# A change to a kernel

A Trainium2 kernel in Tile. Each change is traced through the code before it is run; then its result is given, and at the end why.

## The inputs

From the reference program:

~~~python
D_MODEL = 1024
BATCH = 1
SEQ = 256
DEPTH = 2
ATTN_HEADS = 16
HEAD_DIM = 64
ATTN_WIDTH = ATTN_HEADS * HEAD_DIM
IDX_HEADS = 8
IDX_DIM = 64
IDX_SCALE = (IDX_HEADS ** -0.5) * (IDX_DIM ** -0.5)
TOPK_MAX = 256
Q_BLOCK = 128
ROPE_THETA = 10000.0
D_INNER = 2 * D_MODEL
SSM_HEAD_DIM = 64
SSM_HEADS = D_INNER // SSM_HEAD_DIM
SSM_GROUPS = 4
HEADS_PER_GROUP = SSM_HEADS // SSM_GROUPS
D_STATE = 128
SSM_CONV = 4
SSM_CHUNK = 256
XBC_WIDTH = D_INNER + 2 * SSM_GROUPS * D_STATE
D_FF = 2816
FFN_CONV = 3
EPS = 1e-6
SPLITS = (ATTN_WIDTH, ATTN_WIDTH, ATTN_WIDTH, IDX_HEADS * IDX_DIM, IDX_DIM, IDX_HEADS,
          D_INNER, XBC_WIDTH, SSM_HEADS, D_MODEL, D_MODEL)
IN_WIDTH = sum(SPLITS)
SPLIT_POINTS = tuple(int(v) for v in np.cumsum(SPLITS)[:-1])
DEPTH_2 = 1
N_HEADS = D_MODEL // HEAD_DIM
N_MOBA = N_HEADS // 4
N_FOX = (N_HEADS - N_MOBA) // 2
N_DIL = N_HEADS - N_MOBA - N_FOX
N_ALIBI = N_MOBA + N_DIL
MOBA_BLOCK = 256
MOBA_TOPK = 3
MOBA_QCHUNK = 32
def setup_inputs(seed=0):
    out = dict(first_inputs(seed))
    for name, value in second_inputs(seed + 1).items():
        if name != "x":
            out[name + "_2"] = value
    return out
def setup_inputs(seed=0):
    import zlib
    import numpy as np
    out = dict(_drawn_inputs(seed))
    spreads = {}
    factors = {'q_norm_g': 7.449,
     'k_norm_g': 7.283,
     'ssm_conv_b': 8.0,
     'd_skip': 3.242,
     'ffn_conv_b': 8.0,
     'attn_norm_2': 2.978,
     'q_gain_2': 6.313,
     'k_gain_2': 6.254,
     'out_gain_2': 4.468,
     'mlp_norm_2': 3.542}
    for name, (base, spread) in spreads.items():
        noise = np.random.default_rng([zlib.crc32(name.encode()), seed]).standard_normal(out[name].shape)
        drawn = base * np.exp(spread * noise) if base else spread * noise
        out[name] = __import__('jax').numpy.asarray(drawn.astype(out[name].dtype))
    for name, factor in factors.items():
        out[name] = (out[name] * factor).astype(out[name].dtype)
    return out
~~~

## The kernel

This version passes the check below. Parts that the changes do not touch are left out, as marked.

~~~python
from contextlib import ExitStack
import numpy as np
import concourse.bass as bass
import concourse.tile as tile
from concourse import mybir
from concourse._compat import with_exitstack
F32 = mybir.dt.float32
F32R = mybir.dt.float32r
I32 = mybir.dt.int32
AF = mybir.ActivationFunctionType
OP = mybir.AluOpType
AX = mybir.AxisListType
P = 128
T = 256
TS = T + 2
D = 1024
KD = 8
# ... lines 18 to 26 left out
WB = 4
# ... lines 28 to 32 left out
N_FOX = 6
# ... lines 34 to 42 left out
def block_stack(ctx: ExitStack, tc: tile.TileContext, A, out, dbg=None):
    nc = tc.nc
    pool = ctx.enter_context(tc.tile_pool(name="sb", bufs=1))
    psum = ctx.enter_context(tc.tile_pool(name="ps", bufs=1, space=bass.MemoryType.PSUM))
    def sb(shape, tag, dtype=F32, bufs=1):
# ... lines 48 to 53 stand in the diff
    def show(name, ap):
        if dbg is not None and name in dbg:
            nc.gpsimd.dma_start(dbg[name], ap)
    def bc(ap, shape):
        return ap.broadcast_to(list(shape))
    kc = sb([P, 704], "kc")
    nc.sync.dma_start(kc, A["consts"])
    ident = kc[:, 0:128]
    tri_ones = kc[:, 128:384]
# ... lines 63 to 68 left out
    rows = sb([P, 390], "rows")
# ... lines 70 to 72 left out
    def constants():
        nc.sync.dma_start(rows, A["rows"].partition_broadcast(P))
        nc.sync.dma_start(par[1], A["par1"])
        nc.sync.dma_start(par2, A["par2"])
        V.tensor_copy(identr, ident)
        V.tensor_copy(onehotr, onehot)
        for o, lo in ((0, 0), (P, P), (T, 0)):
            V.tensor_scalar(maskr[:, o:o + P], tri_ones[:, lo:lo + P], -1.0, -NEG, op0=OP.add, op1=OP.mult)
# ... lines 81 to 86 left out
    def log1p_exp(u, shape, tag):
        a = sb(shape, tag + "a")
        z = sb(shape, tag + "z")
        q = sb(shape, tag + "q")
        V.scalar_tensor_tensor(a, u, -1.0, u, op0=OP.mult, op1=OP.max)
        S.activation(a, a, AF.Exp, scale=-1.0)
        V.tensor_scalar(z, a, 2.0, None, op0=OP.add)
        V.reciprocal(z, z)
        V.tensor_tensor(z, a, z, op=OP.mult)
        V.tensor_tensor(a, z, z, op=OP.mult)
        V.tensor_scalar(q, a, 1.0 / 15, None, op0=OP.mult)
        for k in (13, 11, 9, 7, 5, 3):
            V.scalar_tensor_tensor(q, q, 1.0 / k, a, op0=OP.add, op1=OP.mult)
        V.scalar_tensor_tensor(q, q, 1.0, z, op0=OP.add, op1=OP.mult)
        return q
# ... lines 102 to 121 left out
        V.tensor_scalar(half, ang, 0.5, None, op0=OP.mult)
        V.tensor_tensor(x2, half, half, op=OP.mult)
# ... lines 124 to 131 left out
        V.scalar_tensor_tensor(ps_, ps_, 1.0, half, op0=OP.add, op1=OP.mult)
# ... lines 133 to 137 left out
        V.scalar_tensor_tensor(sin, pc_, 1.0, ps_, op0=OP.add, op1=OP.mult)
        V.tensor_scalar(sin, sin, 2.0, None, op0=OP.mult)
        V.tensor_tensor(cos, ps_, ps_, op=OP.mult)
# ... lines 141 to 144 left out
    def rope_tables(g, scale, tag):
        cos, sin = trig["cos"], trig["sin"]
        ct = sb([P, 2, 64], tag + "c")
        st = sb([P, 2, 64], tag + "s")
        for t in range(2):
            if g is None:
                V.tensor_copy(ct[:, t, 0:32], cos[:, t])
                V.tensor_copy(ct[:, t, 32:64], cos[:, t])
                V.tensor_scalar(st[:, t, 0:32], sin[:, t], -1.0, None, op0=OP.mult)
                V.tensor_copy(st[:, t, 32:64], sin[:, t])
            else:
                V.scalar_tensor_tensor(ct[:, t, 0:32], cos[:, t], scale, g[:, 0:32], op0=OP.mult, op1=OP.mult)
                V.scalar_tensor_tensor(ct[:, t, 32:64], cos[:, t], scale, g[:, 32:64], op0=OP.mult, op1=OP.mult)
                V.scalar_tensor_tensor(st[:, t, 0:32], sin[:, t], -scale, g[:, 32:64], op0=OP.mult, op1=OP.mult)
                V.scalar_tensor_tensor(st[:, t, 32:64], sin[:, t], scale, g[:, 0:32], op0=OP.mult, op1=OP.mult)
        return ct, st
# ... lines 161 to 163 left out
    S.activation(ctmp, cact, AF.Tanh, scale=0.5)
    V.scalar_tensor_tensor(cact, ctmp, 1.0, cact, op0=OP.add, op1=OP.mult)
    class Stream:
        def __init__(self, ap):
            self.ap, self.at = ap, 0
        def load(self, n):
            raw = sb([P, 2048], "raw", bufs=RAW)
            nc.sync.dma_start(raw[:, 0:n], self.ap[:, self.at:self.at + n])
            self.at += n
            return raw
    def split(raw, n):
        wh = sb([P, 1024], "wh", F32R, WB)
        wl = sb([P, 1024], "wl", F32R, WB)
        S.copy(wh[:, 0:n], raw)
        V.tensor_tensor(wl[:, 0:n], raw, wh[:, 0:n].bitcast(F32), op=OP.subtract)
        return wh, wl
    def split_act(src, hi, lo):
        S.copy(hi, src)
        V.tensor_tensor(lo, src, hi.bitcast(F32), op=OP.subtract)
    def cm(ws, n_tiles, kt_n, xh, xl, evac):
        total, at = n_tiles * kt_n, 0
        acc = None
        while at < total:
            nb = min(16, total - at)
            raw = ws.load(nb * 128)
            for h0 in range(0, nb, 8):
                hb = min(8, nb - h0)
                wh, wl = split(raw[:, h0 * 128:(h0 + hb) * 128], hb * 128)
# ... lines 192 to 198 stand in the diff
                    TE.matmul(acc, wl[:, w], xh(k), start=False, stop=k == kt_n - 1)
                    if k == kt_n - 1:
                        evac(n, acc)
                    at += 1
                yield
    def tm(ws, width, xh, xl, evac):
        raw = ws.load(8 * width)
        acc = ps_mm()[:, 0:2 * width].rearrange("p (t n) -> p t n", t=2)
        for hf in range(2):
            wh, wl = split(raw[:, hf * 4 * width:(hf + 1) * 4 * width], 4 * width)
            for t in range(2):
                tk = slice(t * P, t * P + P)
                for j in range(4):
                    k = hf * 4 + j
                    w = slice(j * width, (j + 1) * width)
                    TE.matmul(acc[:, t], xh(k)[:, tk], wh[:, w], start=k == 0 and t == 0, stop=False)
                    TE.matmul(acc[:, t], xl(k)[:, tk], wh[:, w], start=False, stop=False)
                    TE.matmul(acc[:, t], xh(k)[:, tk], wl[:, w], start=False, stop=k == 7 and t == 1)
            if hf == 1:
                evac(acc)
            yield
    def first(ws, items, xh, xl, evacs):
# ... lines 221 to 227 stand in the diff
                m = min(part, per - k1)
                wh, wl = split(raw[:, k1 * total:(k1 + m) * total], m * total)
                for j in range(m):
                    k = k0 + k1 + j
                    o = j * total
                    for a, it in zip(acc, items):
                        w = slice(o, o + it[1])
                        o += it[1]
                        if it[0] == "c":
                            c = slice(0, it[2])
                            TE.matmul(a[0:it[1], c], wh[:, w], xh(k)[:, c], start=k == 0, stop=False)
                            TE.matmul(a[0:it[1], c], wh[:, w], xl(k)[:, c], start=False, stop=False)
                            TE.matmul(a[0:it[1], c], wl[:, w], xh(k)[:, c], start=False, stop=k == KD - 1)
                            continue
                        for t in range(2):
                            tk = slice(t * P, t * P + P)
                            b = a[:, t * it[1]:(t + 1) * it[1]]
                            TE.matmul(b, xh(k)[:, tk], wh[:, w], start=k == 0 and t == 0, stop=False)
                            TE.matmul(b, xl(k)[:, tk], wh[:, w], start=False, stop=False)
                            TE.matmul(b, xh(k)[:, tk], wl[:, w], start=False, stop=k == KD - 1 and t == 1)
                yield
        for a, it, ev in zip(acc, items, evacs):
            ev(a[0:it[1]] if it[0] == "c" else a[:, 0:2 * it[1]].rearrange("p (t n) -> p t n", t=2))
    def weave(dense, side):
        dense = list(dense)
        n = sum(d[1] for d in dense)
        done = at = 0
        for g, _ in dense:
            for _ in g:
                done += 1
                while at < len(side) and at * n < done * len(side):
                    side[at]()
                    at += 1
                background()
# ... lines 262 to 275 stand in the diff
            ada_work.pop(0)()
    mods = [sb([P, 48], f"mod{l}") for l in range(2)]
    gains = [sb([P, 16], f"gain{l}") for l in range(2)]
    def pcol(l, name):
        a, b = PC[name]
        return par[l][:, a:b]
    def ada_steps(l, tags=None):
        ws = Stream(A[f"ada{l}"])
        mod, gain = mods[l], gains[l]
        def step(i):
            def f():
                raw = sb([P, 2, 1024], tags[i], bufs=1) if tags else sb([P, 2, 1024], "raw", bufs=RAW)
                nc.sync.dma_start(raw.rearrange("p a b -> p (a b)"), ws.ap[:, i * 2048:(i + 1) * 2048])
# ... lines 289 to 298 left out
                s = slice(2 * i, 2 * i + 2)
# ... lines 300 to 306 left out
    class Norm:
        def __init__(self, n, inv_n, keep=False):
            self.n, self.inv_n, self.seen, self.keep = n, inv_n, 0, keep
        def add(self, x):
            self.seen += 1
            sq = sb([P, T], "nacc" if self.seen == 1 else "t1k", bufs=2 if self.seen == 1 else 9)
# ... lines 313 to 337 left out
    class Normed:
        def __init__(self):
            self.h = sb([P, KD, T], "H0", F32R)
            self.l = sb([P, KD, T], "H1", F32R)
        def add(self, k, rows, gain, shift):
            a = sb([P, T], "t1k", bufs=9)
            V.scalar_tensor_tensor(a, xT[:, k], gain[:, k:k + 1], rows, op0=OP.mult, op1=OP.mult)
# ... lines 345 to 350 left out
        def all(self, rows, gain, shift):
            for k in range(KD):
                self.add(k, rows, gain, shift)
        def parts(self):
            return (lambda k: self.h[:, k]), (lambda k: self.l[:, k])
    class Scaled(Normed):
        def __init__(self, tags):
            self.h = sb([P, KD, TS], tags[0], F32R)
            self.l = sb([P, KD, TS], tags[1], F32R)
        def add(self, k, gain, shift):
# ... lines 361 to 364 left out
            if shift is not None:
                c = bc(shift[:, k:k + 1], [P, 2])
                V.tensor_copy(h[:, T:TS], c)
                V.tensor_tensor(l[:, T:TS], c, h[:, T:TS].bitcast(F32), op=OP.subtract)
    def behind(rows, shifted, ev, n):
        def f(acc):
            u = sb([P, T], "t1k", bufs=9)
            V.tensor_tensor(u, acc[:, 0:T], rows, op=OP.mult)
            if shifted:
                b = sb([P, 1], "sft", bufs=4)
                V.tensor_copy(b, acc[:, T:T + 1])
                S.activation(u, u, AF.Identity, bias=b)
# ... lines 377 to 391 stand in the diff
        t1 = res.rearrange("p t (h d) -> p t h d", d=HD)
        t2 = sb([P, 2, 256], "rp2", bufs=2)[:, :, 0:w].rearrange("p t (h d) -> p t h d", d=HD)
        def tab(x, lo, hi):
            return bc(x[:, :, lo:hi].unsqueeze(2), [P, 2, nh, hi - lo])
        V.tensor_tensor(t1, a4, tab(ct, 0, 64), op=OP.mult)
        V.tensor_tensor(t2[:, :, :, 0:32], a4[:, :, :, 32:64], tab(st, 0, 32), op=OP.mult)
        V.tensor_tensor(t2[:, :, :, 32:64], a4[:, :, :, 0:32], tab(st, 32, 64), op=OP.mult)
        G.tensor_tensor(t1, t1, t2, op=OP.add)
    def head_rstd(acc, nh, tok=None):
# ... lines 401 to 411 left out
        if tok is not None:
            V.tensor_tensor(y.rearrange("p (t h) -> p t h", t=2), y.rearrange("p (t h) -> p t h", t=2),
                            bc(tok.unsqueeze(2), [P, 2, nh]), op=OP.mult)
        return y
    def by_head(dst, src, r, nh):
        V.tensor_tensor(dst.rearrange("p t (h d) -> p t h d", d=HD),
                        src.rearrange("p t (h d) -> p t h d", d=HD),
                        bc(r.rearrange("p (t h) -> p t h", t=2).unsqueeze(3), [P, 2, nh, HD]), op=OP.mult)
    def softmax_steps(p, qt, kt, v, logits, o_evac):
        st = {}
        def scores():
# ... lines 423 to 425 left out
            for j in range(2):
                sc = ps_sd()
                hp = slice(j * HD, (j + 1) * HD)
                TE.matmul(sc[:, 0:P], qt[hp, 0:P], kt[hp, 0:P], start=True, stop=True)
                TE.matmul(sc[:, P:384], qt[hp, P:T], kt[hp, 0:T], start=True, stop=True)
                for t in range(2):
                    o, w = SPAN[t]
                    c = slice(2 * t + j, 2 * t + j + 1)
                    logits(p, t, j, sc[:, o:o + w], pr[:, j, o:o + w], nm[:, c], sm[:, c])
            rs = sb([P, 4], "rsm", bufs=3)
            V.reciprocal(rs, sm)
            for t in range(2):
                o, w = SPAN[t]
# ... lines 439 to 445 stand in the diff
            pb = ps_sd()
            for j in range(2):
                TE.transpose(pa[:, j * P:(j + 1) * P], pr[:, j, 0:P], ident)
            for i in range(2):
                for j in range(2):
                    TE.transpose(pb[:, (i * 2 + j) * P:(i * 2 + j + 1) * P],
# ... lines 452 to 457 stand in the diff
                rows_ = slice(j * HD, (j + 1) * HD)
                hc = slice(h * HD, (h + 1) * HD)
                TE.matmul(po[rows_, 0:P], v[:, 0, hc], pts[:, 0, j], start=True, stop=True)
# ... lines 461 to 467 stand in the diff
    def hi_tiles(n, tags):
        return [sb([P, T], f"Q{i}", F32R) for i in range(16)] + lo_tiles(n - 16, tags)
    def first_layer(l, norm, scaled):
        ws = Stream(A[f"w{l}"])
        mod, gain = mods[l], gains[l]
        rw = rows[:, l * 192:(l + 1) * 192]
        g1h = sb([P, 8], "g1h")
        nd = Normed()
        hh, hl = nd.parts()
        oa = None
        def ev_ga(n, acc):
            nonlocal oa
            if oa is None:
                oa = sb([P, KD, T], "O")
            S.activation(oa[:, n], acc, AF.Tanh, scale=0.5)
        if scaled is None:
            steps = ada_steps(0, ["S0", "S1", "M", "O", "B2", "B3", "S0", "S1"])
            g = first(ws, [("c", P, T)] * 4, hh, hl, [lambda acc, n=n: ev_ga(n, acc[:, 0:T]) for n in range(4)])
            for k in range(KD):
                steps[k]()
                nd.add(k, norm.rows, gain[:, 0:8], mod[:, 0:8])
                if k % 2 == 1:
                    next(g)
            run(g)
            constants()
            rotary()
        else:
            g = first(ws, [("c", P, TS)] * 4, *scaled.parts(),
                      [behind(norm.rows, True, ev_ga, n) for n in range(4)])
            for _ in range(4):
# ... lines 498 to 503 stand in the diff
        V.tensor_scalar(cbh, pcol(l, "conv_b"), 0.5, None, op0=OP.mult)
        qc, qs_ = rope_tables(rw[:, 64:128], -0.125, "rq")
        kc_, ks_ = rope_tables(rw[:, 128:192], 1.0, "rk")
        ic, is_ = rope_tables(None, 1.0, "ri")
        qk = [sb([P, T], f"Q{i}") for i in range(16)]
# ... lines 509 to 516 left out
            def f(acc):
                r = sb([P, 2, 256], "rp1", bufs=2)
                rope(acc, 4, ic, is_, r)
                transpose_heads(r, lambda p: iqt[:, 2 * i + p], 2)
            return f
        def ev_misc(acc):
# ... lines 523 to 527 left out
            V.tensor_tensor(dtu, acc[:, :, 72:104], bc(rw[:, 0:32].unsqueeze(1), [P, 2, 32]), op=OP.add)
        qr = [None] * 4
        def ev_q(i):
            def f(acc):
                qr[i] = head_rstd(acc, 4)
                x = sb([P, 2, 256], "rp1", bufs=2)
                rope(acc, 4, qc, qs_, x)
                transpose_heads(x, lambda p: qk[2 * i + p], 2)
            return f
        def ev_k(i):
            def f(acc):
                r = head_rstd(acc, 4)
                x = sb([P, 2, 256], "rp1", bufs=2)
                rope(acc, 4, kc_, ks_, x)
                by_head(x, x, r, 4)
                transpose_heads(x, lambda p: qk[8 + 2 * i + p], 2)
            return f
        def ev_v(i):
            def f(acc):
                S.copy(v[:, :, i * 256:(i + 1) * 256], acc)
            return f
# ... lines 549 to 551 left out
        def group(i):
            for ev in (ev_q(i), ev_k(i), ev_v(i)):
                yield from tm(ws, 256, hh, hl, ev)
        run(group(0))
        work = [b3[:, 1920:2048], b3[:, 1664:1920]]
        def index_scores(h):
            def f():
                r = slice(h % 2 * HD, (h % 2 + 1) * HD)
                sc = ps_sd()
                TE.matmul(sc[:, 0:P], iqt[r, h // 2, 0:P], ikt[r, 0:P], start=True, stop=True)
                TE.matmul(sc[:, P:384], iqt[r, h // 2, P:T], ikt[r, 0:T], start=True, stop=True)
                rl = sb([P, 384], "rp2", bufs=2)
                S.activation(rl, sc[:, 0:384], AF.Relu)
                for t in range(2):
                    o, w = SPAN[t]
                    prev = cneg[:, T - w:T] if h == 0 else work[t]
                    V.scalar_tensor_tensor(work[t], rl[:, o:o + w], iw[:, t, h:h + 1], prev,
                                           op0=OP.mult, op1=OP.add)
            return f
        def keep(t):
            def f():
                o, w = SPAN[t]
                for _ in range(N_KEEP // 8):
                    m8 = sb([P, 8], "m8", bufs=2)
                    V.max(m8, work[t])
                    V.match_replace(work[t], m8, work[t], TAKEN)
                V.tensor_scalar(work[t], work[t], -2e38, -NEG, op0=OP.is_gt, op1=OP.mult)
                V.tensor_tensor(amask[:, o:o + w], work[t], cneg[:, T - w:T], op=OP.subtract)
# ... lines 580 to 583 left out
        def o_evac(p, po):
# ... lines 585 to 587 left out
        def logits(p, t, j, sc, dst, nm, sm):
            o, w = SPAN[t]
            h4 = 2 * p % 4 + j
            V.tensor_tensor_reduce(dst, sc, amask[:, o:o + w], qr[p // 2][:, 4 * t + h4:4 * t + h4 + 1], 3e38,
                                   op0=OP.add, op1=OP.min, accum_out=nm)
            S.activation(dst, dst, AF.Exp, scale=-1.0, bias=nm, accum_out=sm)
# ... lines 594 to 596 left out
        bcm = sb([P, KD, T], "M")
        def ev_xbc(n, acc):
            ch = n + 16 if n < 8 else n - 8
            dst = bcm[:, n] if n < 8 else xs[ch // 8][:, ch % 8]
            c = sb([P, T], "t1k", bufs=9)
# ... lines 602 to 605 left out
            th = sb([P, T], "t1k", bufs=9)
# ... lines 607 to 609 left out
            th = sb([P, T], "t1k", bufs=9)
# ... lines 611 to 614 left out
        weave([(group(i), 6) for i in range(1, 4)] + [(cm(ws, 24, 8, hh, hl, ev_xbc), 24)], side)
# ... lines 616 to 618 left out
        yh = []
        yl = []
        core = {}
        def steps_dt():
# ... lines 623 to 632 left out
            pc = ps_sd()
            TE.matmul(pc[0:64, 0:T], a2[:, 0].rearrange("p a b -> p (a b)"), tri_ones, start=True, stop=False)
            TE.matmul(pc[0:64, P:T], a2[:, 1].rearrange("p a b -> p (a b)"), tri_ones[:, 0:P], start=False, stop=True)
            csf = sb([64, T], "csf")
# ... lines 637 to 641 left out
            pn = ps_sd()
            for t in range(2):
                TE.transpose(pn[:, t * 32:(t + 1) * 32], csf[0:32, t * P:(t + 1) * P], ident[0:32, 0:32])
            ncs = sb([P, 2, 32], "ncs")
# ... lines 646 to 648 left out
            def f():
                pcb = ps_sd()
                TE.matmul(pcb[:, 0:T], bcm[:, g, 0:P], bcm[:, 4 + g], start=True, stop=True)
                TE.matmul(pcb[:, T:384], bcm[:, g, P:T], bcm[:, 4 + g, P:T], start=True, stop=True)
                cb = sb([P, 384], "rp1", bufs=2)
                S.copy(cb, pcb[:, 0:384])
                xd = sb([P, 2, 512], "PT", bufs=2)
                for t in range(2):
                    px = ps_sd()
                    for j in range(4):
                        c = 4 * g + j
                        TE.transpose(px[:, j * P:(j + 1) * P], xs[c // 8][:, c % 8, t * P:(t + 1) * P], ident)
                    V.tensor_tensor(xd[:, t].rearrange("p (h d) -> p h d", d=HD),
                                    px.rearrange("p (h d) -> p h d", d=HD),
                                    bc(core["dt"][:, t, 8 * g:8 * g + 8].unsqueeze(2), [P, 8, HD]), op=OP.mult)
                core.update(cb=cb, xd=xd)
            return f
        def pair(c):
            def f():
                py = ps_sd()
                for j in range(2):
                    h = 2 * c + j
                    pd = ps_sd()
                    TE.matmul(pd[:, 0:384], bc(onehotr[:, h:h + 1], [64, P]), core["cs2"], start=True, stop=False)
                    TE.matmul(pd[:, 0:384], identr, maskr, start=False, stop=True)
                    e = sb([P, 384], "rp2", bufs=2)
                    S.activation(e[:, 0:T], pd[:, 0:T], AF.Exp, bias=core["ncs"][:, 0, h:h + 1])
                    S.activation(e[:, T:384], pd[:, T:384], AF.Exp, bias=core["ncs"][:, 1, h:h + 1])
                    w = e
                    V.tensor_tensor(w, e, core["cb"], op=OP.mult)
                    r = slice(j * HD, (j + 1) * HD)
                    hc = slice((h % 8) * HD, (h % 8 + 1) * HD)
                    TE.matmul(py[r, 0:T], core["xd"][:, 0, hc], w[:, 0:T], start=True, stop=False)
                    TE.matmul(py[r, P:T], core["xd"][:, 1, hc], w[:, T:384], start=False, stop=True)
                x = xs[c // 8][:, c % 8]
                V.scalar_tensor_tensor(x, x, pcol(l, "d_skip")[:, c:c + 1], py[:, 0:T], op0=OP.mult, op1=OP.add)
            return f
        def group_end(g):
            def f():
                tiles = [xs[c // 8][:, c % 8] for c in range(4 * g, 4 * g + 4)]
                nm = Norm(4, 0.25 / 512)
                for x in tiles:
                    nm.add(x)
                pb = nm.rows
                if g % 2 == 0:
                    yl.append(sb([P, KD, T], ("B2", "B3")[g // 2], F32R))
                for c in range(4 * g, 4 * g + 4):
                    x = xs[c // 8][:, c % 8]
                    V.scalar_tensor_tensor(x, x, gs[:, c:c + 1], pb, op0=OP.mult, op1=OP.mult)
                    yh.append(sb([P, T], f"Q{c}", F32R))
                    split_act(x, yh[c], yl[c // 8][:, c % 8])
# ... lines 700 to 710 left out
        for g in range(2):
            side += [group_start(g)] + [pair(c) for c in range(4 * g, 4 * g + 4)]
# ... lines 713 to 716 left out
        weave([(cm(ws, 4, 8, hh, hl, lambda n, acc: ev_ga(4 + n, acc)), 4),
               (cm(ws, 8, 8, lambda k: ath[k], lambda k: atl[k], ev_oa), 8)], side)
        side = []
        for g in range(2, 4):
            side += [group_start(g)] + [pair(c) for c in range(4 * g, 4 * g + 4)]
        zgen = cm(ws, 16, 8, hh, hl, ev_z)
        for c in range(16):
            if c % 2 == 0 or c % 8 == 1:
                side.pop(0)()
# ... lines 726 to 729 left out
        for _ in zgen:
            pass
        if l == 0:
            show("oa", oa[:, 0]), show("y0", xs[0][:, 0]), show("dt", core["dt"]), show("ncs", core["ncs"])
        mh = sb([P, KD, T], "S0", F32R)
        ml = sb([P, KD, T], "S1", F32R)
        def ev_os(i):
            def f(n, acc):
                k = 2 * i + n
                b = sb([P, T], "t1k", bufs=9)
                V.scalar_tensor_tensor(b, tg[n], 1.0, acc, op0=OP.add, op1=OP.mult)
                G.tensor_tensor(oa[:, k], oa[:, k], b, op=OP.add)
                split_act(oa[:, k], mh[:, k], ml[:, k])
            return f
        for i in range(4):
            run(cm(ws, 2, 8, hh, hl, ev_gate))
            run(cm(ws, 2, 16, lambda k: yh[k], lambda k: yl[k // 8][:, k % 8], ev_os(i)))
        V.tensor_scalar(g1h, mod[:, 16:24], 0.5, None, op0=OP.mult)
        norm = Norm(KD, 1.0 / D, True)
        sc = Scaled(("M", "O"))
        def ev_out(n, acc):
# ... lines 751 to 757 stand in the diff
        hh, hl = nd.parts()
        fwh = sb([P, 22, 3], "fwh")
        fbh = sb([P, 22], "fbh")
        fw = pcol(l, "ffn_w").rearrange("p (a b) -> p a b", b=3)
# ... lines 762 to 765 left out
        def ev_up(n, acc):
            i, gate = divmod(n, 2)
            w3 = fwh[:, i] if gate else fw[:, i]
            b_ = fbh[:, i:i + 1] if gate else pcol(l, "ffn_b")[:, i:i + 1]
            c = sb([P, T], "t1k", bufs=9)
# ... lines 771 to 774 left out
            if not gate:
                val[0] = c
                return
            th = sb([P, T], "t1k", bufs=9)
# ... lines 779 to 783 left out
        g = first(ws, [("c", P, TS)] * 4, *sc.parts(), [behind(norm.rows, True, ev_up, n) for n in range(4)])
        for _ in range(4):
            next(g)
        nd.all(norm.rows, gain[:, 8:16], mod[:, 24:32])
        ph = hi_tiles(22, ("M",))
        pl = lo_tiles(22, ("B2", "B3", "S0"))
        run(g)
        run(cm(ws, 40, 8, hh, hl, lambda n, acc: ev_up(n + 4, acc)))
        norm2 = Norm(KD, 1.0 / D, True)
        sc = Scaled(("S1", "O"))
# ... lines 794 to 801 left out
        run(cm(ws, 8, 22, lambda k: ph[k], lambda k: pl[k], ev_down))
        show(f"x{l}", xT)
        return norm2, sc
    def second_layer(norm, sc):
# ... lines 806 to 808 left out
        ws = Stream(A["w2"])
        nd = Normed()
        hh, hl = nd.parts()
        qk = [sb([P, T], f"Q{i}") for i in range(16)]
# ... lines 813 to 816 left out
        fx = sb([P, 2, 6], "fx")
        def ev_qk(i, which, tok=None):
            def f(acc):
                r = head_rstd(acc, 4, tok)
                x = sb([P, 2, 256], "rp1", bufs=2)
                V.tensor_tensor(x, acc, bc(gains[:, which, i * 256:(i + 1) * 256].unsqueeze(1), [P, 2, 256]),
                                op=OP.mult)
                by_head(x, x, r, 4)
                transpose_heads(x, lambda p: qk[8 * which + 2 * i + p], 2)
            return f
        def ev_v(i, tok=None):
            def f(acc):
                dst = v[:, :, i * 256:(i + 1) * 256]
                if tok is None:
                    S.copy(dst, acc)
                    return
                for t in range(2):
                    S.activation(dst[:, t], acc[:, t], AF.Copy, scale=tok[:, t:t + 1])
            return f
        g = first(ws, [("t", 256)] * 3, *sc.parts(), [ev_qk(0, 0, norm.tok), ev_qk(0, 1, norm.tok), ev_v(0, norm.tok)])
        for _ in range(8):
            next(g)
        nd.all(norm.rows, par2[:, 0:8], None)
        run(g)
# ... lines 841 to 885 stand in the diff
        def logits(p):
            def f(p, t, j, sc, dst, nm, sm):
                h = 2 * p + j
                w = SPAN[t][1]
# ... lines 890 to 896 stand in the diff
                    return
                dil = h >= N_MOBA + N_FOX
                slope = SLOPES[h - N_MOBA - N_FOX] if dil else SLOPES[N_DIL + h]
                tab = dist_dil if dil else dist
                V.scalar_tensor_tensor(dst, tab[:, lo:T], slope, sc, op0=OP.mult, op1=OP.add)
                V.tensor_reduce(nm, dst, AX.X, OP.max, negate=True)
                if not dil:
                    S.activation(dst, dst, AF.Exp, bias=nm, accum_out=sm)
                else:
                    S.activation(dst, dst, AF.Exp, bias=nm)
                    V.scalar_tensor_tensor(dst, dst, 1.0, mult_dil[:, lo:T], op0=OP.mult, op1=OP.mult,
                                           accum_out=sm)
            return f
        og = sb([P, KD], "og")
        V.tensor_copy(og, par2[:, 8:16])
        V.tensor_scalar(og[:, 2:5], par2[:, 10:13], 0.5, None, op0=OP.mult)
        yh = [None] * KD
        yl = [None] * KD
        def group_norm(a, b):
            def f():
                nm = Norm(b - a, 1.0 / (128 * (b - a)))
                for k in range(a, b):
                    nm.add(y[:, k])
                for k in range(a, b):
                    V.scalar_tensor_tensor(y[:, k], y[:, k], og[:, k:k + 1], nm.rows, op0=OP.mult, op1=OP.mult)
                    if a == 2:
                        V.scalar_tensor_tensor(y[:, k], gf[:, k - 2], 1.0, y[:, k], op0=OP.add, op1=OP.mult)
                    yh[k] = sb([P, T], f"Q{k}", F32R)
# ... lines 925 to 938 stand in the diff
        def ev_out(n, acc):
# ... lines 940 to 946 stand in the diff
        ph = pl = None
        def ev_up(n, acc):
            r = sb([P, T], "t1k", bufs=9)
# ... lines 950 to 952 left out
        g = first(ws, [("c", P, T)] * 4, *sc.parts(), [behind(norm.rows, False, ev_up, n) for n in range(4)])
        for _ in range(4):
            next(g)
        nd.all(norm.rows, par2[:, 16:24], None)
        ph = hi_tiles(32, ("S0", "S1"))
        pl = lo_tiles(32, ("B2", "B3", "M", "O"))
        run(g)
        run(cm(ws, 28, 8, hh, hl, lambda n, acc: ev_up(n + 4, acc)))
# ... lines 961 to 963 left out
        run(cm(ws, 8, 32, lambda k: ph[k], lambda k: pl[k], ev_down))
    norm, scaled = Norm(KD, 1.0 / D, True), None
    for k in range(KD):
# ... lines 967 to 971 left out
def _cm(w, tiles=None):
    k, n = w.shape
    b = w.reshape(k // P, P, n // P, P).transpose(1, 2, 0, 3)
    if tiles is not None:
        b = b[:, tiles]
    return b.reshape(P, -1)
def _first(ws):
    return _tm(np.concatenate(ws, axis=1))
def _tm(w):
    return w.reshape(KD, P, -1).transpose(1, 0, 2).reshape(P, -1)
def _cols(v):
    return v.reshape(-1, P).T
def _pack_first(i, l):
    w = i["w_in"][l]
    ga, gm = w[:, 8808:9832], w[:, 9832:10856]
    parts = [_first([ga[:, 128 * n:128 * n + 128] for n in range(4)]), _tm(w[:, 3072:3328]), _tm(w[:, 3328:3584]),
             _tm(np.concatenate([w[:, 3584:3656], w[:, 8776:8808]], axis=1))]
    parts += [_tm(w[:, c + 256 * j:c + 256 * j + 256]) for j in range(4) for c in (0, 1024, 2048)]
    parts += [_cm(w[:, 5704:8776], list(range(16, 24)) + list(range(16)))]
    parts += [_cm(ga, [4, 5, 6, 7]), _cm(i["w_attn_o"][l])]
    parts.append(_cm(w[:, 3656:5704]))
# ... lines 993 to 1007 stand in the diff
    k = np.arange(P)
    q = np.arange(P)[:, None]
    z = np.zeros((P, 704), np.float32)
# ... lines 1011 to 1025 left out
def _layout(i):
    i = {k: np.asarray(v) for k, v in i.items()}
    a = {}
    a["consts"], a["tables"] = _consts()
    a["xT"] = np.ascontiguousarray(i["x"][0].T.reshape(KD, P, T).transpose(1, 0, 2))
    a["c"] = i["c"]
    a["pos"] = np.ascontiguousarray(i["positions"].reshape(2, P).T)
    rows = []
    order = [n for k in range(8) for n in (k, 8 + k)] + list(range(16, 48))
    for l in range(2):
# ... lines 1036 to 1043 left out
        rows += [i["dt_bias"][l], i["a_log"][l], i["q_norm_g"][l], i["k_norm_g"][l]]
    rows.append(i["b_forget_2"][0])
    a["rows"] = np.concatenate(rows)[None]
# ... lines 1047 to 1063 left out
~~~

## The check

Each version is built for the chip and then run in the instruction-level simulator with its race detector on. The run must end, and the outputs must be finite and agree with the reference within bounds. A version can fail by a data race, a semaphore race, a deadlock, NaN or inf, wrong values, a read of memory that it has not written, or a refusal by the build. The simulator fills memory that was never written with NaN and refuses most reads of bytes that still belong to an earlier tile. Tile gives a tile its slot at its first write; tiles of one tag take their slots in the order in which the code first writes them, while other ready work may be reordered; a deadlock over slots is found when the kernel is built.

## Change 1, to the kernel above

~~~diff
--- before.py
+++ after.py
@@ -48,6 +48,10 @@
         return pool.tile(list(shape), dtype, tag=tag, name=tag, bufs=bufs)
     def ps_mm():
         return psum.tile([P, 512], F32, tag="mm", name="mm", bufs=4)
+    wide = {"on": False, "n": 0}
+    def ps_acc():
+        wide["n"] += 1
+        return ps_sd() if wide["on"] and wide["n"] % 2 else ps_mm()
     def ps_sd():
         return psum.tile([P, 512], F32, tag="sd", name="sd", bufs=4)
     V, S, G, TE = nc.vector, nc.scalar, nc.gpsimd, nc.tensor
@@ -192,7 +196,7 @@
                 for b in range(hb):
                     n, k = divmod(at, kt_n)
                     if k == 0:
-                        acc = ps_mm()[:, 0:T]
+                        acc = ps_acc()[:, 0:T]
                     w = slice(b * 128, b * 128 + 128)
                     TE.matmul(acc, wh[:, w], xh(k), start=k == 0, stop=False)
                     TE.matmul(acc, wh[:, w], xl(k), start=False, stop=False)
@@ -221,7 +225,7 @@
         total = sum(i[1] for i in items)
         per = min(KD, 2048 // total)
         part = max(1, 1024 // total)
-        acc = [ps_mm() for _ in items]
+        acc = [ps_acc() for _ in items]
         for k0 in range(0, KD, per):
             raw = ws.load(per * total)
             for k1 in range(0, per, part):
@@ -262,14 +266,27 @@
         while at < len(side):
             side[at]()
             at += 1
-    def run(g):
+    def run(g, items=()):
+        items, n = list(items), 0
         for _ in g:
+            n += 1
             background()
+            while items and items[0][0] <= n:
+                items.pop(0)[1]()
+        for i in items:
+            i[1]()
     ada_work = []
     tick = {"n": 0.0, "per": 1.0}
     def pace(per):
         tick.update(n=0.0, per=per)
+    later = []
+    def defer(steps, f):
+        later.append([steps, f])
     def background():
+        for d in later:
+            d[0] -= 1
+        while later and later[0][0] <= 0:
+            later.pop(0)[1]()
         tick["n"] += 1
         if ada_work and tick["n"] >= tick["per"]:
             tick["n"] -= tick["per"]
@@ -377,15 +394,14 @@
             ev(n, u)
         return f
     def transpose_heads(src, dst, n_pairs):
-        for p0 in range(0, n_pairs, 2):
-            m = min(2, n_pairs - p0)
+        def f():
             pt = ps_sd()
-            for j in range(m):
+            for j in range(n_pairs):
                 for t in range(2):
-                    TE.transpose(pt[:, j * T + t * P: j * T + (t + 1) * P],
-                                 src[:, t, (p0 + j) * P:(p0 + j + 1) * P], ident)
-            for j in range(m):
-                S.copy(dst(p0 + j), pt[:, j * T:(j + 1) * T])
+                    TE.transpose(pt[:, j * T + t * P: j * T + (t + 1) * P], src[:, t, j * P:(j + 1) * P], ident)
+            for j in range(n_pairs):
+                S.copy(dst(j), pt[:, j * T:(j + 1) * T])
+        defer(3, f)
     def rope(acc, nh, ct, st, res):
         a4 = acc.rearrange("p t (h d) -> p t h d", d=HD)
         w = nh * HD
@@ -439,7 +455,7 @@
                 for j in range(2):
                     S.activation(pr[:, j, o:o + w], pr[:, j, o:o + w], AF.Copy, scale=rs[:, 2 * t + j:2 * t + j + 1])
             st["pr"] = pr
-        def values():
+        def turned():
             pr = st["pr"]
             pts = sb([P, 3, 2, P], "PT", bufs=2)
             pa = ps_sd()
@@ -452,6 +468,9 @@
                                  pr[:, j, P + i * P:2 * P + i * P], ident)
             S.copy(pts[:, 0].rearrange("p j n -> p (j n)"), pa[:, 0:T])
             S.copy(pts[:, 1:3].rearrange("p i j n -> p (i j n)"), pb)
+            st["pts"] = pts
+        def values():
+            pts = st["pts"]
             po = ps_sd()
             for j in range(2):
                 h = 2 * p + j
@@ -461,7 +480,7 @@
                 TE.matmul(po[rows_, P:T], v[:, 0, hc], pts[:, 1, j], start=True, stop=False)
                 TE.matmul(po[rows_, P:T], v[:, 1, hc], pts[:, 2, j], start=False, stop=True)
             o_evac(p, po[:, 0:T])
-        return [scores, values]
+        return [scores, turned, values]
     def lo_tiles(n, tags):
         big = [sb([P, KD, T], g_, F32R) for g_ in tags]
         return [big[i // 8][:, i % 8] for i in range(n)]
@@ -498,6 +517,7 @@
                 next(g)
             nd.all(norm.rows, gain[:, 0:8], mod[:, 0:8])
             run(g)
+        wide["on"] = False
         cwh = sb([P, 24, 4], "cwh")
         cbh = sb([P, 24], "cbh")
         V.tensor_scalar(cwh.rearrange("p a b -> p (a b)"), pcol(l, "conv_w"), 0.5, None, op0=OP.mult)
@@ -751,7 +771,10 @@
             V.scalar_tensor_tensor(xT[:, n], acc, g1h[:, n:n + 1], xT[:, n], op0=OP.mult, op1=OP.add)
             norm.add(xT[:, n])
             sc.add(n, gain[:, 8:16], mod[:, 24:32])
-        run(cm(ws, 8, 8, lambda k: mh[:, k], lambda k: ml[:, k], ev_out))
+        wide["on"] = True
+        run(first(ws, [("c", P, T)] * 4, lambda k: mh[:, k], lambda k: ml[:, k],
+                  [lambda acc, n=n: ev_out(n, acc[:, 0:T]) for n in range(4)]))
+        run(cm(ws, 4, 8, lambda k: mh[:, k], lambda k: ml[:, k], lambda n, acc: ev_out(n + 4, acc)))
         if l == 0:
             show("x_mid", xT)
         nd = Normed()
@@ -841,45 +864,53 @@
         gf = sb([P, 3, T], "O")
         def ev_g(n, acc):
             S.activation(gf[:, n], acc, AF.Tanh, scale=0.5)
+        wide["on"] = False
+        gate = {}
         raw = ws.load(48)
         wh, wl = split(raw[:, 0:48], 48)
-        acc = ps_mm()[0:6, 0:T]
-        for k in range(KD):
-            w = slice(6 * k, 6 * k + 6)
-            TE.matmul(acc, wh[:, w], hh(k), start=k == 0, stop=False)
-            TE.matmul(acc, wh[:, w], hl(k), start=False, stop=False)
-            TE.matmul(acc, wl[:, w], hh(k), start=False, stop=k == 7)
-        ft = sb([6, T], "t1k", bufs=9)
-        S.copy(ft, acc)
-        pf = ps_sd()
-        for t in range(2):
-            TE.transpose(pf[:, t * 6:(t + 1) * 6], ft[:, t * P:(t + 1) * P], ident[0:6, 0:6])
-        V.tensor_tensor(fx, pf[:, 0:12].rearrange("p (t h) -> p t h", t=2),
-                        bc(rows[:, 384:390].unsqueeze(1), [P, 2, 6]), op=OP.add)
-        def group(i):
-            for ev in (ev_qk(i, 0), ev_qk(i, 1), ev_v(i)):
-                yield from tm(ws, 256, hh, hl, ev)
-        q = log1p_exp(fx, [P, 2, 6], "lf")
-        lf = sb([P, 2, 32], "lf32")
-        V.memset(lf, 0.0)
-        lfm = sb([P, 2, 6], "lfm")
-        V.tensor_scalar(lfm, fx, 0.0, None, op0=OP.min)
-        V.scalar_tensor_tensor(lf[:, :, 0:6], q, -2.0, lfm, op0=OP.mult, op1=OP.add)
-        pc = ps_sd()
-        TE.matmul(pc[0:32, 0:T], lf[:, 0], tri_ones, start=True, stop=False)
-        TE.matmul(pc[0:32, P:T], lf[:, 1], tri_ones[:, 0:P], start=False, stop=True)
-        cum = sb([32, T], "csf")
-        S.copy(cum, pc[0:32, 0:T])
-        pn = ps_sd()
-        for t in range(2):
-            TE.transpose(pn[:, t * 32:(t + 1) * 32], cum[:, t * P:(t + 1) * P], ident[0:32, 0:32])
-        cumt = sb([P, 2, 32], "ncs")
-        V.tensor_copy(cumt.rearrange("p a b -> p (a b)"), pn[:, 0:64])
-        fmask = sb([P, N_FOX, T], "M")
-        for h in range(N_FOX):
+        def forget_logits():
+            acc = ps_sd()[0:6, 0:T]
+            for k in range(KD):
+                w = slice(6 * k, 6 * k + 6)
+                TE.matmul(acc, wh[:, w], hh(k), start=k == 0, stop=False)
+                TE.matmul(acc, wh[:, w], hl(k), start=False, stop=False)
+                TE.matmul(acc, wl[:, w], hh(k), start=False, stop=k == 7)
+            ft = sb([6, T], "t1k", bufs=9)
+            S.copy(ft, acc)
+            gate["ft"] = ft
+        def forget_log():
             pf = ps_sd()
-            TE.matmul(pf[:, 0:T], bc(ident[0:32, h:h + 1], [32, P]), cum, start=True, stop=True)
-            V.tensor_copy(fmask[:, h], pf[:, 0:T])
+            for t in range(2):
+                TE.transpose(pf[:, t * 6:(t + 1) * 6], gate["ft"][:, t * P:(t + 1) * P], ident[0:6, 0:6])
+            V.tensor_tensor(fx, pf[:, 0:12].rearrange("p (t h) -> p t h", t=2),
+                            bc(rows[:, 384:390].unsqueeze(1), [P, 2, 6]), op=OP.add)
+            q = log1p_exp(fx, [P, 2, 6], "lf")
+            lf = sb([P, 2, 32], "lf32")
+            V.memset(lf, 0.0)
+            lfm = sb([P, 2, 6], "lfm")
+            V.tensor_scalar(lfm, fx, 0.0, None, op0=OP.min)
+            V.scalar_tensor_tensor(lf[:, :, 0:6], q, -2.0, lfm, op0=OP.mult, op1=OP.add)
+            gate["lf"] = lf
+        def forget_sums():
+            lf = gate["lf"]
+            pc = ps_sd()
+            TE.matmul(pc[0:32, 0:T], lf[:, 0], tri_ones, start=True, stop=False)
+            TE.matmul(pc[0:32, P:T], lf[:, 1], tri_ones[:, 0:P], start=False, stop=True)
+            cum = sb([32, T], "csf")
+            S.copy(cum, pc[0:32, 0:T])
+            gate["cum"] = cum
+        def forget_tables():
+            cum = gate["cum"]
+            pn = ps_sd()
+            for t in range(2):
+                TE.transpose(pn[:, t * 32:(t + 1) * 32], cum[:, t * P:(t + 1) * P], ident[0:32, 0:32])
+            gate["cumt"] = sb([P, 2, 32], "ncs")
+            V.tensor_copy(gate["cumt"].rearrange("p a b -> p (a b)"), pn[:, 0:64])
+            gate["mask"] = sb([P, N_FOX, T], "M")
+            for h in range(N_FOX):
+                pf = ps_sd()
+                TE.matmul(pf[:, 0:T], bc(ident[0:32, h:h + 1], [32, P]), cum, start=True, stop=True)
+                V.tensor_copy(gate["mask"][:, h], pf[:, 0:T])
         y = sb([P, KD, T], "S0")
         def o_evac(p, po):
             S.copy(y[:, p], po)
@@ -890,7 +921,7 @@
                 lo = T - w
                 if N_MOBA <= h < N_MOBA + N_FOX:
                     f_ = h - N_MOBA
-                    V.scalar_tensor_tensor(dst, sc, cumt[:, t, f_:f_ + 1], fmask[:, f_, 0:w],
+                    V.scalar_tensor_tensor(dst, sc, gate["cumt"][:, t, f_:f_ + 1], gate["mask"][:, f_, 0:w],
                                            op0=OP.add, op1=OP.subtract)
                     V.tensor_tensor_reduce(dst, dst, cneg[:, lo:T], -1.0, 3e38, op0=OP.add, op1=OP.min, accum_out=nm)
                     S.activation(dst, dst, AF.Exp, scale=-1.0, bias=nm, accum_out=sm)
@@ -925,14 +956,18 @@
                     yl[k] = sb([P, T], f"Q{8 + k}", F32R)
                     split_act(y[:, k], yh[k], yl[k])
             return f
-        def pairs(a, b):
-            return [f for p in range(a, b) for f in softmax_steps(p, qk[p], qk[8 + p], v, logits(p), o_evac)]
-        weave([(group(1), 6)], pairs(0, 2))
-        weave([(group(2), 6)], pairs(2, 4) + [group_norm(0, 2)])
-        weave([(group(3), 6)], pairs(4, 6))
-        weave([(cm(ws, 3, 8, hh, hl, ev_g), 3)], pairs(6, 8))
-        group_norm(2, 5)()
-        group_norm(5, 8)()
+        def group_steps():
+            for i, evs in ((1, (0, 1)), (2, (0, 1)), (1, (2,)), (3, (0, 1)), (2, (2,)), (3, (2,))):
+                for e in evs:
+                    yield from tm(ws, 256, hh, hl, ev_v(i) if e == 2 else ev_qk(i, e))
+            yield from cm(ws, 3, 8, hh, hl, ev_g)
+        pair = [softmax_steps(p, qk[p], qk[8 + p], v, logits(p), o_evac) for p in range(8)]
+        at = {0: (4, 5, 6), 1: (5, 6, 7), 2: (8, 11, 12), 3: (9, 12, 13), 4: (12, 17, 18), 5: (14, 18, 19),
+              6: (18, 19, 20), 7: (19, 20, 21)}
+        items = [(at[p][i], pair[p][i]) for p in range(8) for i in range(3)]
+        items += [(1, forget_logits), (2, forget_log), (4, forget_sums), (5, forget_tables),
+                  (9, group_norm(0, 2)), (21, group_norm(2, 5)), (22, group_norm(5, 8))]
+        run(group_steps(), sorted(items, key=lambda x: x[0]))
         show("y2", y)
         norm = Norm(KD, 1.0 / D, True)
         sc = Scaled(("S1", "O"))
@@ -940,7 +975,10 @@
             V.tensor_tensor(xT[:, n], acc, xT[:, n], op=OP.add)
             norm.add(xT[:, n])
             sc.add(n, par2[:, 16:24], None)
-        run(cm(ws, 8, 8, lambda k: yh[k], lambda k: yl[k], ev_out))
+        wide["on"] = True
+        run(first(ws, [("c", P, T)] * 4, lambda k: yh[k], lambda k: yl[k],
+                  [lambda acc, n=n: ev_out(n, acc[:, 0:T]) for n in range(4)]))
+        run(cm(ws, 4, 8, lambda k: yh[k], lambda k: yl[k], lambda n, acc: ev_out(n + 4, acc)))
         show("x2", xT)
         nd = Normed()
         hh, hl = nd.parts()
@@ -993,15 +1031,16 @@
     for j in range(4):
         parts += [_cm(gm, [2 * j, 2 * j + 1]), _cm(i["w_ssm_o"][l], [2 * j, 2 * j + 1])]
     up = i["w_up"][l]
-    parts += [_cm(i["w_out"][l]), _first([up[:, 128 * n:128 * n + 128] for n in (0, 22, 1, 23)]),
+    parts += [_first([i["w_out"][l][:, 128 * n:128 * n + 128] for n in range(4)]), _cm(i["w_out"][l], [4, 5, 6, 7]), _first([up[:, 128 * n:128 * n + 128] for n in (0, 22, 1, 23)]),
               _cm(up, [t for n in range(2, 22) for t in (n, 22 + n)]), _cm(i["w_down"][l])]
     return np.concatenate(parts, axis=1)
 def _pack_second(i):
     w = i["w_in_2"][0]
     parts = [_first([w[:, c:c + 256] for c in (0, 1024, 2048)]), _tm(w[:, 3072:3078])]
-    parts += [_tm(w[:, c + 256 * j:c + 256 * j + 256]) for j in range(1, 4) for c in (0, 1024, 2048)]
+    parts += [_tm(w[:, 1024 * c + 256 * j:1024 * c + 256 * j + 256])
+              for j, cs in ((1, (0, 1)), (2, (0, 1)), (1, (2,)), (3, (0, 1)), (2, (2,)), (3, (2,))) for c in cs]
     up = i["w_up_2"][0]
-    parts += [_cm(w[:, 3078:3462]), _cm(i["w_out_2"][0]), _first([up[:, 128 * n:128 * n + 128] for n in range(4)]),
+    parts += [_cm(w[:, 3078:3462]), _first([i["w_out_2"][0][:, 128 * n:128 * n + 128] for n in range(4)]), _cm(i["w_out_2"][0], [4, 5, 6, 7]), _first([up[:, 128 * n:128 * n + 128] for n in range(4)]),
               _cm(up, list(range(4, 32))), _cm(i["w_down_2"][0])]
     return np.concatenate(parts, axis=1)
 def _consts():
~~~

### Trace

1. Hunks in order.
- `ps_acc`: while `wide["on"]`, alternates PSUM tags "sd" and "mm" (4 slots each).
- `cm` and `first` take accumulators from `ps_acc`.
- `run` gains timed `items`. `defer` and `later` are new, and `background()` counts them down.
- `transpose_heads` is deferred by 3 `background()` calls. It reads "rp1" (bufs 2) and writes "Q*", `iqt` or `ikt` through one "sd" tile.
- `values` splits into `turned` ("PT", pa, pb) and `values` (po).
- `wide` is off after the opening `first` of each layer and on before the out projection.
- The out projection becomes `first` of 4 plus `cm` of 4.
- Second layer: the forget gate becomes four timed items. `wh`, `wl` (tags with WB = 4) are split before the run. The definition of `group` is removed.
- `group_steps` reorders the q, k, v projections and sets the timetable `at`.
- Host packing is changed to match.

2. Counting rule. `run` does `for _ in g: n += 1; background()`, then runs the items. `tm` calls `evac(acc)` before its second `yield`. A `defer(3, f)` issued in the evac of step s is decremented at s, s+1 and s+2. It therefore runs in the `background()` of step s+2, before the items or side work of that step.

3. Second layer, `first` with `("t", 256)` × 3. total = 768, per = min(8, 2) = 2, part = 1, so there are 8 yields, all consumed by `for _ in range(8): next(g)`. The next `run(g)` resumes the generator, which runs the evacs and ends without a yield, so there is no `background()`. Two transposes stay in `later` with count 3. In `run(group_steps(), ...)` they fire at n = 3, and `at[0]` starts scores at 4. qk[0], qk[1], qk[8] and qk[9] are written before pair 0 reads them.

4. Timetable of `group_steps`, evac steps: q1 at 2, k1 at 4, q2 at 6, k2 at 8, v1 at 10, q3 at 12, k3 at 14, v2 at 16, v3 at 18. `cm` of 24 blocks yields 19, 20, 21, and `gf[:, n]` is written at 19+n. Transposes fire at 4, 6, 8, 10, 14, 16.
- Pairs 2, 3 need k1 (6); scores at 8, 9. Values need v1 (10) and run at 12, 13.
- Pairs 4, 5 need k2 (10); scores at 12, 14. Values need v2 (16) and run at 18, 19.
- Pairs 6, 7 need k3 (16); scores at 18, 19. Values need v3 (18) and run at 20, 21.
- FOX heads 4..9 are pairs 2..4, first at 8; `forget_tables` is at 5.
- `group_norm(2, 5)` at 21 follows `gf[:, 2]` and pair 4; `group_norm(5, 8)` runs last.
Each read has its writer earlier in the traced order.

5. Do two-slot tags run out in the second layer? "rp1": q0 and k0 hold both slots. The q1 evac at step 2 writes a third tile, whose slot frees when the transpose of q0 (traced at step 3) completes. The VectorE write is traced before the TensorE reader that frees its slot. The transposes need only x0, `ident` and an "sd" slot. Between them on TensorE lie the step-3 matmuls into a new "mm" tile and the `forget_log` transposes. Those matmuls need `wl` from VectorE, split after the stalled write. Tile may reorder ready work, so the scheduler can put the transposes first. A slot cycle is possible here but not shown.

6. "wh"/"wl": the forget split holds one of 4 slots until `forget_logits` at step 1; step 1 takes a second. The "PT" tiles: turned at 5, 6 against values at 6, 7 (pair 0's values sorts before pair 1's turned at 6); at 18 to 20, at most two are live. For `pr`, its `bufs` line is left out; pairs 2 and 3 are live until 11 and 12 and pair 4 is written at 12 after turned 3 by stable sort. At 18, pairs 5 and 6 overlap, two live.

7. "Q" tags, bufs 1: `group_norm(0, 2)` at 9 makes new "Q0", "Q1", "Q8", "Q9", whose old tiles were last read at 4 and 5. Later norms follow scores 7 at 19. That order closes.

8. `wide` in `first`: two "sd" and two "mm" tiles. The out projection evacs call `norm.add`, whose PSUM use is left out; two "sd" slots remain. In layer 1's opening `first`, `wide` is still on from layer 0; same split. Accumulator tiles never share a bank; those of `cm` and of the "c" items begin with `start=k == 0`, those of the "t" items with `start=k == 0 and t == 0`. Packing: `_first` gives per k 512 columns, matching total = 512, per = 4, part = 2; `_cm(..., [4, 5, 6, 7])` matches `ev_out(n + 4)`. The `_pack_second` order equals the tuple in `group_steps`.

9. First layer, where the side lists were not retimed. `run(group(0))` has 6 steps: q evac at 2 fires at 4, k evac at 4 fires at 6. So qk[0], qk[1], qk[8], qk[9] are written inside the run. Earlier `iqt` and `ikt` transposes fire by step 3 of that run at the latest. The lambdas close over `i`, a parameter of `ev_q(i)`, so late binding is harmless.

10. The weave: `[(group(i), 6) ...]` plus `cm` of 24, n = 18 + 24 = 42. `cm(ws, 24, 8, ...)` has 192 blocks, 8 per yield, 24 yields. In `weave`, side work runs before `background()`, so a deferred write is visible to side work from step s+3. Group 1: k evac at 4, visible at 7. Group 2: visible at 13. Group 3: k evac at 16, visible at 19. Side item `at` runs when `at * 42 < done * len(side)`. The side holds 8 `index_scores`, 2 `keep`, then the softmax steps, now 3 per pair: about 34 items if built by concatenation (lines 580 to 596 and 611 to 614 are left out). With 34: pair 2 scores at index 16 needs done ≥ 20; pair 4 at index 22, done ≥ 28; pair 6 at index 28, done ≥ 35. All lie well after 7, 13, 19, and after v evacs at 6, 12, 18. How the list of three is consumed is not printed; an unpack into two names would stop the build.

11. Removed `group` in `second_layer`: its uses go with the `weave` lines. The removed PSUM block took no explicit waits with it; Tile derives them from the access history.

12. Returning to step 5. By the rule that tiles of one tag are first written in code order, "rp1" tile 3 waits on a release traced one step later. On "mm": the k0 or q0 accumulators are freed by their evacs; step 1–2 and step 3–4 take two slots of four. On "sd": `forget_logits` and `forget_log` tiles are freed by ScalarE and VectorE reads; `forget_log` is traced after the stalled write but does not depend on it. The deferred transpose takes the next "sd" slot after them, and at most two earlier ones are live, so a slot exists without the stalled write. `head_rstd` may take PSUM in left-out lines, before the stalled write. No cycle in data or slots appears; only queue order could make one, and the scheduler orders by readiness.

13. Weighing. No read before its write and no index fault was found. The riskiest new access is the third "rp1" write at step 2 of `group_steps`, whose slot is freed by `defer(3, f)` at step 3 with a free "sd" slot. A slot deadlock at build is the leading residual fault, SBUF being unchanged. The forecast is a pass.

Verdict before the run: it passes the check (chance of passing: 62 in 100).

### Result

The version passed the check.

## Why change 1 passed

A near version read memory that it had not written, or went out of bounds:

~~~text
RuntimeError: Attempt to read data for sbuf tensor Q0_15867 (id: 1972) accessed memory that's potentially conflicting with
  - Q0_13607 (line 48, id: 1707)
~~~

From that version to this one (the hunks that bear on the fault; 6 others are left out):

~~~diff
--- before.py
+++ after.py
@@ -267,7 +267,13 @@
             side[at]()
             at += 1
-    def run(g):
+    def run(g, items=()):
+        items, n = list(items), 0
         for _ in g:
+            n += 1
             background()
+            while items and items[0][0] <= n:
+                items.pop(0)[1]()
+        for i in items:
+            i[1]()
     ada_work = []
     tick = {"n": 0.0, "per": 1.0}
@@ -941,12 +957,16 @@
                     split_act(y[:, k], yh[k], yl[k])
             return f
-        def pairs(a, b):
-            return [f for p in range(a, b) for f in softmax_steps(p, qk[p], qk[8 + p], v, logits(p), o_evac)]
-        weave([(group(1), 6)], pairs(0, 2))
-        weave([(group(2), 6)], pairs(2, 4) + [group_norm(0, 2)])
-        weave([(group(3), 6)], pairs(4, 6))
-        weave([(cm(ws, 3, 8, hh, hl, ev_g), 3)], pairs(6, 8))
-        group_norm(2, 5)()
-        group_norm(5, 8)()
+        def group_steps():
+            for i, evs in ((1, (0, 1)), (2, (0, 1)), (1, (2,)), (3, (0, 1)), (2, (2,)), (3, (2,))):
+                for e in evs:
+                    yield from tm(ws, 256, hh, hl, ev_v(i) if e == 2 else ev_qk(i, e))
+            yield from cm(ws, 3, 8, hh, hl, ev_g)
+        pair = [softmax_steps(p, qk[p], qk[8 + p], v, logits(p), o_evac) for p in range(8)]
+        at = {0: (4, 5, 6), 1: (5, 6, 7), 2: (8, 11, 12), 3: (9, 12, 13), 4: (12, 17, 18), 5: (14, 18, 19),
+              6: (18, 19, 20), 7: (19, 20, 21)}
+        items = [(at[p][i], pair[p][i]) for p in range(8) for i in range(3)]
+        items += [(1, forget_logits), (2, forget_log), (4, forget_sums), (5, forget_tables),
+                  (9, group_norm(0, 2)), (21, group_norm(2, 5)), (22, group_norm(5, 8))]
+        run(group_steps(), sorted(items, key=lambda x: x[0]))
         show("y2", y)
         norm = Norm(KD, 1.0 / D, True)
~~~

The weak place is the start of attention in `second_layer`. `transpose_heads` now ends in `defer(3, f)`, and `for _ in range(8): next(g)` uses up all 8 yields of `first`. The following `run(g)` traces the evacs with no `background()` call, so the copies into qk[0], qk[1], qk[8] and qk[9] stay pending with count 3.

The rule comes from the code and the message: a tile must be written in traced order before it is read, and until then its bytes may still belong to an earlier tile, here the earlier one of that tag. Here `run` calls `background()` before `items.pop(0)[1]()`. The copies fire at n = 3, and `0: (4, 5, 6)` puts the scores of pair 0 at 4.

The near version kept `weave([(group(1), 6)], pairs(0, 2))`. There side work comes before `background()`, and `at * n < done * len(side)` holds for `at = 0` at the first yield. The scores of pair 0 read `qt[hp, 0:P]` before the copy was traced. That fits the refused read of `Q0_15867`; `Q0_13607` is likely the "Q0" of `hi_tiles(22, ("M",))` in the previous layer. The original kernel had the same `weave` line, protected by transposes issued inside the evac. A run on a chip: not run.

The trace in hindsight. Step 3 decided it: copies at n = 3, scores at 4.

Step 2 says the deferred call runs "before the items or side work of that step". In `weave`, side work runs before `background()`; step 10 corrects this. Step 6 says "At 18, pairs 5 and 6 overlap": the stable sort traces pair 5's `turned` before pair 6's `scores`; the two live `pr` tiles are pairs 4 and 5, from 14 to 17.

The pass settles the "rp1" slot cycle (steps 5, 12, 13) and the unpack doubt in step 10. Steps 6, 8, 9, 10 and 12 rested partly on left-out lines; 34 items was a guess.

To carry over. When a write is deferred by a count of `background()` calls, count the calls between the deferral and the first traced read, including a `run(g)` that ends without a yield. Check in each driver loop whether the readers run before or after the countdown.
